# A change to a kernel

A Trainium2 kernel in raw Bass. Each change is traced through the code before it is run; then its result is given, and at the end why.

## The inputs

From the reference program:

~~~python
D_MODEL = 1024
BATCH = 1
SEQ = 256
DEPTH = 1
HQ_A = 8
HKV_A = 2
DH_A = 64
WINDOW = 128
BLOCK_A = 128
H_B = 4
DK_B = 128
DV_B = 256
GK_RANK = 16
GATE_NORMALIZER = 16.0
CHUNK_B = 64
SUB_B = 16
D_FF = 2816
CONV_W = 3
EPS = 1e-6
QA_W = HQ_A * DH_A
KVA_W = HKV_A * DH_A
QKB_W = H_B * DK_B
VB_W = H_B * DV_B
SPLITS = (QA_W, KVA_W, KVA_W, QKB_W, QKB_W, VB_W, VB_W, GK_RANK, D_MODEL, D_MODEL)
IN_W = QA_W + 2 * KVA_W + 2 * QKB_W + 2 * VB_W + GK_RANK + 2 * D_MODEL
DEPTH_2 = 2
N_EVEN = (DEPTH_2 + 1) // 2
N_ODD = DEPTH_2 // 2
POOL_WINDOWS = (2, 4, 8, 16)
POOL_GROUPS = len(POOL_WINDOWS)
POOL_GROUP_DIM = D_MODEL // POOL_GROUPS
SSM_EXPAND = 2
SSM_D_INNER = SSM_EXPAND * D_MODEL
SSM_HEAD_DIM = 64
SSM_N_HEADS = SSM_D_INNER // SSM_HEAD_DIM
SSM_N_GROUPS = 8
SSM_HEADS_PER_GROUP = SSM_N_HEADS // SSM_N_GROUPS
SSM_D_STATE = 128
SSM_CONV = 4
SSM_CHUNK = 128
SSM_BC_DIM = SSM_N_GROUPS * SSM_D_STATE
SSM_CONV_DIM = SSM_D_INNER + 2 * SSM_BC_DIM
N_EXPERTS = 8
def setup_inputs(seed=0):
    out = dict(first_inputs(seed))
    for name, value in second_inputs(seed + 1).items():
        if name != "x":
            out[name + "_2"] = value
    return out
def setup_inputs(seed=0):
    import zlib
    import numpy as np
    out = dict(_drawn_inputs(seed))
    spreads = {}
    factors = {'q_norm_g': 2.897, 'k_norm_g': 3.176, 'sinks': 9.761, 'conv_b': 2.866}
    for name, (base, spread) in spreads.items():
        noise = np.random.default_rng([zlib.crc32(name.encode()), seed]).standard_normal(out[name].shape)
        drawn = base * np.exp(spread * noise) if base else spread * noise
        out[name] = jnp.asarray(drawn.astype(out[name].dtype))
    for name, factor in factors.items():
        out[name] = (out[name] * factor).astype(out[name].dtype)
    return out
~~~

## The kernel

This version passes the check below. Parts that the changes do not touch are left out, as marked.

~~~python
import concourse.bass as bass
from concourse import mybir
from contextlib import ExitStack
F32 = mybir.dt.float32
F32R = mybir.dt.float32r
BF16 = mybir.dt.bfloat16
I32 = mybir.dt.int32
ALU = mybir.AluOpType
ACT = mybir.ActivationFunctionType
AX = mybir.AxisListType
P = 128
S = 256
T = S // P
D = 1024
DC = D // P
# ... lines 16 to 34 left out
NE, FE = 8, 3584
MAX_TASKS = NE + (2 * S - NE) // P
UC = 2048
RAW, SPL = 6, 3
WB = 512
def schedule():
    first, at = {}, 0
    for name, n in (("in", 24), ("wa", 2), ("wb", 4), ("wo", 4), ("ffn0", 33), ("pool", 1), ("ffn1", 33),
                    ("dt", 1), ("xbc", 16), ("z", 8), ("sout", 8), ("moe", 0)):
        first[name] = at
        at += n
    return first
UNIT = schedule()
# ... lines 48 to 60 left out
def block_kernel(nc, I, out, stop="all"):
    ctx = ExitStack()
    with ctx:
# ... lines 64 to 77 left out
        moe_gate_v = I["moe_w_gate_2"][0].rearrange("e (k p) n -> p e k n", p=P)
# ... lines 79 to 87 left out
        a1_hi = sb("a1_hi", [P, DC, S], F32R)
        a1_lo = sb("a1_lo", [P, DC, S], F32R)
# ... lines 90 to 99 left out
        tasks = sb("tasks", [1, 16], I32)
# ... lines 101 to 125 left out
        ps = [ctx.enter_context(nc.psum_tensor(f"ps{b}", [P, 512], F32)) for b in range(8)]
        raw_full = [sem(f"raw_full{k}") for k in range(RAW)]
        hi_done, lo_done, unit_used = sem("hi_done"), sem("lo_done"), sem("unit_used")
# ... lines 129 to 131 left out
        x_new, sq_sum, h_ready = sem("x_new"), sem("sq_sum"), sem("h_ready")
# ... lines 133 to 138 left out
            def link(self, ins):
                self.n += 1
                ins.then_inc(self.sem, 1)
                self.eng.wait_ge(self.sem, self.base * self.per + self.n)
# ... lines 143 to 149 left out
        UPD = {"mix": 4, "ffn0": 8, "pool": 12, "ffn1": 16, "ssd": 20}
        def used(u, rounds=0):
            return RAW * rounds + u + 1
        def load(sp, u, src, rounds=0, part=None):
            if u >= RAW:
                sp.wait_ge(lo_done, RAW * rounds + u - RAW + 1)
            k, n = src.shape[-2], src.shape[-1]
            dst = raw[:, u % RAW, 0:k * n].rearrange("p (k n) -> p k n", k=k) if part is None else part
            return sp.dma_start(dst, src).then_inc(raw_full[u % RAW], 16)
        LAST = [UNIT["ffn0"], UNIT["pool"], UNIT["ffn1"], UNIT["dt"], UNIT["moe"], UNIT["moe"] + 1000][level]
        def split_hi(act, u, rounds=0):
            if u >= LAST:
                return
            act.wait_ge(raw_full[u % RAW], 16 * rounds + 16 * (u // RAW + 1))
            if u >= SPL:
                act.wait_ge(unit_used, RAW * rounds + u - SPL + 1)
            nc.scalar.activation(w_hi[:, u % SPL, :], raw[:, u % RAW, :], ACT.Copy).then_inc(hi_done, 1)
        def split_lo(dve, u, rounds=0):
            if u >= LAST:
                return
            dve.wait_ge(hi_done, RAW * rounds + u + 1)
            nc.vector.tensor_tensor(w_lo[:, u % SPL, :], raw[:, u % RAW, :], w_hi[:, u % SPL, :].bitcast(F32),
                                    ALU.subtract).then_inc(lo_done, 1)
# ... lines 173 to 176 left out
        def mm_rows(pe, u, banks, rounds=0, n=WB, halves=(0, 1), turn=None):
            for half in halves:
                if turn:
                    pe.wait_ge(turn_lo, TURN[turn] + 2 * half + 2)
                pe.wait_ge(lo_done, RAW * rounds + u + half + 1)
# ... lines 182 to 188 left out
                last.then_inc(unit_used, 1)
        def mm_cols(pe, u, outs, rounds=0, n=WB, turn=None):
            for half in range(2):
                if turn:
                    pe.wait_ge(turn_lo, TURN[turn] + 2 * half + 2)
                pe.wait_ge(lo_done, RAW * rounds + u + half + 1)
# ... lines 195 to 201 left out
                last.then_inc(unit_used, 1)
        def mm_down(pe, u, src_hi, src_lo, banks, first, last_one, rounds=0, tiles=T, nk=2):
            pe.wait_ge(lo_done, RAW * rounds + u + 1)
            slot = u % SPL
            for k in range(nk):
                for t in range(tiles):
                    lh, ll = src_hi[:, k, t * P:(t + 1) * P], src_lo[:, k, t * P:(t + 1) * P]
                    for half in range(2):
                        cols = slice(k * D + half * 512, k * D + (half + 1) * 512)
                        mm = mm3(banks[2 * t + half][:, :], lh, ll, w_hi[:, slot, cols], w_lo[:, slot, cols],
                                 first and k == 0, last_one and k == nk - 1)
            mm.then_inc(unit_used, 1)
# ... lines 214 to 216 left out
        def norm_act(act, name, chain):
# ... lines 218 to 220 left out
            for t in range(T):
                if name not in ("mix", "final"):
                    act.wait_ge(x_new, 4 * n - 2 + 2 * t)
# ... lines 224 to 233 left out
        def turn_pe(pe, name, src, chunks):
            for b in range(chunks // 2):
# ... lines 236 to 238 left out
                for c in (2 * b, 2 * b + 1):
                    for t in range(T):
                        at = (c % 2) * S + t * P
# ... lines 242 to 268 left out
        def chunks_of(buf):
            def at(c, n):
                return buf[:, c, :] if n == 1 else buf[:, c:c + n, :]
            return at
        def chunks_two(b0, b1):
            def at(c, n):
# ... lines 275 to 280 left out
        AT_BANKS = ((4,), (5,), (6, 7), (4, 5))
# ... lines 282 to 287 left out
        def tiles(v):
# ... lines 289 to 327 left out
        m_sg, m_act, m_y = region(4096, 512), region(4608, 512), region(5120, D)
# ... lines 329 to 339 left out
        f_one, f_tap, f_conv, f_silu, f_mult, f_hi, f_lo, f_vec = (
            sem("f_" + k) for k in ("one", "tap", "conv", "silu", "mult", "hi", "lo", "vec"))
# ... lines 342 to 344 left out
        c_vec, c_tap, c_one, c_two, c_conv, c_silu = (sem("c_" + k) for k in ("vec", "tap", "one", "two", "conv", "silu"))
# ... lines 346 to 349 left out
        r_T, r_h, r_lg, r_m, r_e, r_g, r_rank, r_tab, r_diag, r_bc = (
            sem("r_" + k) for k in ("T", "h", "lg", "m", "e", "g", "rank", "tab", "diag", "bc"))
        m_pk, m_gather, m_ahi, m_alo, m_silu, m_mult, m_tr, m_phi, m_plo, m_y_done, m_scat = (
            sem("m_" + k) for k in ("p", "gather", "ahi", "alo", "silu", "mult", "tr", "phi", "plo", "y", "scat"))
# ... lines 354 to 356 left out
        def _(pool):
            n = [0]
            def link(ins):
                n[0] += 1
                ins.then_inc(s_const, 1)
                pool.wait_ge(s_const, n[0])
# ... lines 363 to 389 left out
            for n in range(T * LEVELS):
# ... lines 391 to 395 left out
                nc.gpsimd.tensor_tensor(to_right, right, middle, ALU.subtract).then_inc(gl_d, 1)
            pool.wait_ge(gl_a, T * LEVELS + 1)
            nc.gpsimd.tensor_tensor(g_e[:, 0], g_b[:, 0, :, P - 1:P].to_broadcast([P, HB, P]), g_b[:, 0],
                                    ALU.subtract).then_inc(gl_i, 1)
            if level >= PHASES.index("pool"):
                pool.wait_ge(x_new, UPD["mix"])
                K = Chain(pool, "band_chain")
                for g in range(4):
                    w = 2 << g
                    first, across, second = (p_band[:, g, k * P:(k + 1) * P] for k in range(3))
# ... lines 406 to 416 left out
                pool.wait_ge(x_new, UPD["ffn0"])
# ... lines 418 to 438 left out
            if level >= PHASES.index("all"):
                pool.wait_ge(x_new, UPD["ssd"])
# ... lines 441 to 444 left out
                pool.wait_ge(r_g, 1)
                n_tasks = pool.value_load(tasks[0:1, 15:16], min_val=1, max_val=MAX_TASKS)
                L = Chain(pool, "task_chain")
                with pool.Fori(0, n_tasks) as i:
                    L.again(i, 3)
                    pool.wait_ge(x_new, 4 * i + UPD["ssd"])
# ... lines 451 to 464 left out
                    nc.gpsimd.tensor_tensor(m_p, m_p, m_pt, ALU.add).then_inc(m_pk, 1)
                    L.close()
        @block.sync
        def _(sp):
# ... lines 469 to 475 left out
            with sp.Fori(1, 3) as i:
                for b in range(3):
                    for half in range(2):
                        u = u0 + 2 * b + half
                        sp.wait_ge(lo_done, RAW * i + u - RAW + 1)
                        sp.dma_start(raw[:, u % RAW, :].rearrange("p (k n) -> p k n", k=4),
                                     w_in_v[:, 4 * half:4 * half + 4, bass.ds((3 * i + b) * WB, WB)]
                                     ).then_inc(raw_full[u % RAW], 16)
# ... lines 484 to 489 left out
            def ffn(f):
                u0 = UNIT[f"ffn{f}"]
                gate, up, down = ffn_gate_v[f], ffn_up_v[f], ffn_down_v[f]
# ... lines 493 to 495 left out
                two(u0, gate, slice(0, WB))
                two(u0 + 2, up, slice(0, WB))
                with sp.Fori(0, 4) as i:
                    two(u0 + 4, gate, bass.ds(i * WB + WB, WB), i)
                    for half in range(2):
                        load(sp, u0 + 6 + half, down[:, bass.ds(4 * i + 2 * half, 2), :], i)
                    two(u0 + 8, up, bass.ds(i * WB + WB, WB), i)
                views = [raw[:, (u0 + 28 + half) % RAW, :].rearrange("p (k n) -> p k n", k=4) for half in range(2)]
                for half in range(2):
                    sp.wait_ge(lo_done, u0 + 28 + half - RAW + 1)
                    sp.dma_start(views[half][:, :, 256:512], up[:, 4 * half:4 * half + 4, 5 * WB:FF]
                                 ).then_inc(up_tail, 16)
                sp.wait_ge(up_tail, 32 * (f + 1))
                for half in range(2):
                    load(sp, u0 + 28 + half, gate[:, 4 * half:4 * half + 4, 5 * WB:FF],
                         part=views[half][:, :, 0:256])
                for k in range(3):
                    load(sp, u0 + 30 + k, down[:, 16 + 2 * k:18 + 2 * k, :])
# ... lines 514 to 519 left out
            if level >= 4:
                load(sp, UNIT["dt"], ssd_in_v[:, :, DI + XBC:DI + XBC + NH])
                u0 = UNIT["xbc"]
                with sp.Fori(0, 2) as i:
                    for b in range(3):
                        for half in range(2):
                            load(sp, u0 + 2 * b + half,
                                 ssd_in_v[:, 4 * half:4 * half + 4, bass.ds(i * 3 * WB + DI + b * WB, WB)], i)
                for b in range(6, 8):
                    for half in range(2):
                        load(sp, u0 + 2 * b + half,
                             ssd_in_v[:, 4 * half:4 * half + 4, DI + b * WB:DI + (b + 1) * WB])
                for b in range(4):
                    for half in range(2):
                        load(sp, UNIT["z"] + 2 * b + half,
                             ssd_in_v[:, 4 * half:4 * half + 4, b * WB:(b + 1) * WB])
                for k in range(8):
                    load(sp, UNIT["sout"] + k, ssd_out_v[:, 2 * k:2 * k + 2, :])
            if level >= 5:
                M0 = UNIT["moe"]
                sp.wait_ge(r_tab, 1)
                n_tasks = sp.value_load(tasks[0:1, 15:16], min_val=1, max_val=MAX_TASKS)
                def moe_load(u, src, rounds):
                    sp.wait_ge(lo_done, RAW * rounds + (M0 + u - RAW + 1))
                    sp.dma_start(raw[:, (M0 + u) % RAW, :].rearrange("p (k n) -> p k n", k=src.shape[-2]),
                                 src).then_inc(raw_full[(M0 + u) % RAW], 16)
                with sp.Fori(0, n_tasks) as i:
                    e = sp.value_load(tasks[0:1, bass.ds(i, 1)], min_val=0, max_val=NE - 1)
                    def two(u, src, cols, rounds):
                        for half in range(2):
                            moe_load(u + half, src[:, bass.ds(e, 1), 4 * half:4 * half + 4, cols]
                                     .rearrange("p a k n -> p (a k) n"), rounds)
                    def down(u, k0, rounds):
                        for half in range(2):
                            moe_load(u + half, moe_down_v[:, bass.ds(e, 1), bass.ds(k0 + 2 * half, 2), :]
                                     .rearrange("p a k n -> p (a k) n"), rounds)
                    two(0, moe_gate_v, slice(0, WB), 7 * i)
                    two(2, moe_up_v, slice(0, WB), 7 * i)
                    with sp.Fori(1, 7) as j:
                        n = 7 * i + j - 1
                        two(4, moe_gate_v, bass.ds(j * WB, WB), n)
# ... lines 561 to 568 stand in the diff
            else:
                sp.wait_ge(fin_done, 1)
                sp.dma_start(out_v, fin_o).then_inc(s_out, 16)
            sp.wait_ge(s_out, 16)
        @block.scalar
        def _(act):
            C = Chain(act, "act_chain")
            def row(group, at, src):
                act.dma_start(vrow[at:at + src.shape[0], group, :], src).then_inc(s_vrow, 16)
# ... lines 578 to 585 left out
            for at, name in ((V_QG, "q_norm_g"), (V_KG, "k_norm_g")):
                for half in range(2):
                    act.dma_start(vrow[at:at + 1, 0, half * DH:(half + 1) * DH], I[name]).then_inc(s_vrow, 16)
# ... lines 589 to 608 left out
            for u in range(2):
                split_hi(act, u0 + u)
            def in_block(b, rounds, cols, n=WB):
                for u in (u0 + 2 * b + 2, u0 + 2 * b + 3):
                    split_hi(act, u, rounds)
                act.wait_ge(unit_used, used(u0 + 2 * b + 1, rounds))
                nc.scalar.activation(z[:, 0, cols], ps[2 * (b % 3)][:, 0:n], ACT.Copy).then_inc(z_act, 1)
            with act.Fori(0, 2) as i:
                for b in range(3):
                    in_block(b, i, bass.ds(i * 3 * WB + b * WB, WB))
# ... lines 619 to 639 left out
            for v in range(12, 24):
# ... lines 641 to 660 left out
                if v % 2:
                    b = v // 2
                    n = min(WB, IN_W - b * WB)
                    act.wait_ge(unit_used, used(u0 + v))
                    nc.scalar.activation(z[:, 0, b * WB:b * WB + n], ps[2 * (b % 2)][:, 0:n], ACT.Copy).then_inc(z_act, 1)
            act.wait_ge(z_dve, 12)
            nc.scalar.activation(z[:, :, C_RB:C_RB + VB], z[:, :, C_RB:C_RB + VB], ACT.Silu).then_inc(gl_r, 1)
# ... lines 668 to 707 left out
            def ffn(f):
# ... lines 709 to 718 left out
                def step(us, rounds, gate_unit, i, nf=4, dst=0, hi=True):
                    split_hi(act, us[0], rounds)
                    split_hi(act, us[1], rounds)
                    act.wait_ge(unit_used, used(gate_unit, rounds))
# ... lines 723 to 727 left out
                    if f == 0:
                        act.wait_ge(f_conv, i + 1)
                        nc.scalar.activation(f_sg[:, 0:nf, :], f_acc[:, 0:nf, :], ACT.Silu).then_inc(f_silu, 1)
# ... lines 731 to 738 left out
                    nc.scalar.activation(a1_hi[:, dst:dst + nf, :], f_p[:, 0:nf, :], ACT.Copy).then_inc(f_hi, 1)
# ... lines 740 to 753 left out
            if level >= 4:
# ... lines 755 to 765 left out
                def conv_block(b, rounds, blk, chunk):
                    split_hi(act, X0 + 2 * b + 3, rounds)
                    act.wait_ge(unit_used, used(X0 + 2 * b + 1, rounds))
# ... lines 769 to 775 left out
                    split_hi(act, X0 + 2 * b + 4, rounds)
                    act.wait_ge(c_conv, blk + 1)
                    nc.scalar.activation(chunk, c_acc, ACT.Silu).then_inc(c_silu, 1)
                    act.wait_ge(c_silu, blk + 1)
                with act.Fori(0, 2) as i:
# ... lines 781 to 790 left out
                for b in range(4):
                    split_hi(act, Z0 + 2 * b + 3)
                    split_hi(act, Z0 + 2 * b + 4)
                    act.wait_ge(unit_used, used(Z0 + 2 * b + 1))
                    for t in range(T):
                        last = nc.scalar.activation(zs[:, t, b * WB:(b + 1) * WB], ps[4 + 2 * (b % 2) + t][:, :], ACT.Silu)
# ... lines 797 to 816 left out
                turn_act(act, "y", chunks_two(a0_hi, a1_hi), 2 * DC, lambda c: V_GN + c)
                for u in range(3, 8):
                    split_hi(act, O0 + u)
            if level >= 5:
                M0 = UNIT["moe"]
# ... lines 822 to 833 left out
                                                ps[2 + k][:, :].rearrange("p (a s) -> p a s", a=2), ACT.Copy)
                last.then_inc(r_g, 1)
                split_hi(act, M0)
                split_hi(act, M0 + 1)
                def tokens_hi(i):
                    act.wait_ge(m_gather, i + 1)
                    for b in range(2):
                        for c in range(4 * b, 4 * b + 4):
                            last = nc.scalar.activation(a0_hi[:, c, 0:P], ps[6 + b][:, (c % 4) * P:(c % 4 + 1) * P],
                                                        ACT.Copy, scale=vec[:, V_MOE + c:V_MOE + c + 1])
                        last.then_inc(m_ahi, 1)
                def product_hi(n):
# ... lines 846 to 880 stand in the diff
            C = Chain(dve, "dve_chain")
            norm_dve(dve, "mix", C)
            dve.wait_ge(s_vec, 1)
            turn_dve(dve, "mix", chunks_of(a0_hi), chunks_of(a0_lo), DC, lambda c: V_MIX + c)
            u0 = UNIT["in"]
            for u in range(2):
                split_lo(dve, u0 + u)
            def in_block(b, rounds, cols, n=WB):
                for u in (u0 + 2 * b + 2, u0 + 2 * b + 3):
                    split_lo(dve, u, rounds)
                dve.wait_ge(unit_used, used(u0 + 2 * b + 1, rounds))
                nc.vector.tensor_copy(z[:, 1, cols], ps[2 * (b % 3) + 1][:, 0:n]).then_inc(z_dve, 1)
            with dve.Fori(0, 2) as i:
                for b in range(3):
                    in_block(b, i, bass.ds(i * 3 * WB + b * WB, WB))
# ... lines 896 to 908 left out
            def at_maximum(step):
# ... lines 910 to 912 left out
                for i, bank in enumerate(AT_BANKS[step]):
                    last = nc.vector.tensor_tensor(
                        at_s[step][:, i * 512:(i + 1) * 512].rearrange("p (c k) -> p c k", c=per),
                        ps[bank][:, :].rearrange("p (c k) -> p c k", c=per), bcast(amask[:, S - w:S], 1, per), ALU.add)
# ... lines 917 to 921 left out
                nc.vector.tensor_tensor(at_sink[step], sinks[:, 4 * j:4 * j + 4], at_neg[step],
                                        ALU.add).then_inc(at_m, 1)
            def at_divide(t):
                dve.wait_ge(at_o, 2 * t + 2)
                rs = stat[:, 8 + 8 * t:16 + 8 * t]
                C.link(nc.vector.tensor_tensor(rs, rs, stat[:, 40 + 8 * t:48 + 8 * t], ALU.add))
# ... lines 928 to 935 left out
            nc.vector.tensor_reduce(stat[:, 8:28].rearrange("p (t h) -> p t h", t=T),
                                    at_sq.rearrange("p t (h d) -> p t h d", d=DH), AX.X, ALU.add).then_inc(at_ss, 1)
            for v in range(12, 24):
                split_lo(dve, u0 + v + 2)
# ... lines 940 to 954 left out
                if v % 2:
                    b = v // 2
                    n = min(WB, IN_W - b * WB)
                    dve.wait_ge(unit_used, used(u0 + v))
                    nc.vector.tensor_copy(z[:, 1, b * WB:b * WB + n], ps[2 * (b % 2) + 1][:, 0:n]).then_inc(z_dve, 1)
# ... lines 960 to 1012 left out
            dve.wait_ge(unit_used, used(u0 + 1))
# ... lines 1014 to 1021 left out
            dve.wait_ge(unit_used, used(UNIT["wb"] + 3))
            for t in range(T):
                for half in range(2):
                    at = slice(half * 512, (half + 1) * 512)
# ... lines 1026 to 1032 left out
            def update(u_last):
                dve.wait_ge(unit_used, used(u_last))
                for t in range(T):
                    for half in range(2):
                        at = slice(half * 512, (half + 1) * 512)
                        nc.vector.tensor_tensor(x[:, t, at], x[:, t, at], ps[4 + 2 * t + half][:, :],
                                                ALU.add).then_inc(x_new, 1)
            update(UNIT["wo"] + 3)
            def ffn(f):
# ... lines 1042 to 1045 left out
                def step(us, rounds, up_unit, i, nf=4, dst=0):
# ... lines 1047 to 1072 left out
                    dve.wait_ge(unit_used, used(up_unit, rounds))
# ... lines 1074 to 1078 left out
                    nc.vector.tensor_tensor(a1_lo[:, dst:dst + nf, :], f_p[:, 0:nf, :],
                                            a1_hi[:, dst:dst + nf, :].bitcast(F32), ALU.subtract).then_inc(f_lo, 1)
# ... lines 1081 to 1089 left out
            if level >= 2:
# ... lines 1091 to 1097 left out
                nc.vector.tensor_tensor(p_band[:, :, 0:P], p_band[:, :, 0:P], bcast(ident, 1, 4),
                                        ALU.subtract).then_inc(pl_ready, 1)
# ... lines 1100 to 1103 left out
                dve.wait_ge(unit_used, used(UNIT["pool"]))
                for t in range(T):
                    for half in range(2):
                        at = slice(half * 512, (half + 1) * 512)
                        o = p_tmp[:, (2 * t + half) * 512:(2 * t + half + 1) * 512]
                        C.link(nc.vector.tensor_tensor(o, ps[4 + 2 * t + half][:, :], p_scale[:, at], ALU.mult))
                        nc.vector.tensor_tensor(x[:, t, at], x[:, t, at], o, ALU.add).then_inc(x_new, 1)
            if level >= 3:
                ffn(1)
            if level >= 4:
# ... lines 1114 to 1117 left out
                dve.wait_ge(unit_used, used(D0))
                nc.vector.tensor_tensor(lgt.rearrange("p (t h) -> p t h", t=T),
                                        ps[6][:, 0:T * NH].rearrange("p (t h) -> p t h", t=T),
                                        bcast(dt_bias, 1, T), ALU.add).then_inc(sd_y, 1)
# ... lines 1122 to 1159 left out
                nc.vector.tensor_tensor(tend, ps[7][:, 64:128], acs, ALU.subtract).then_inc(sd_te, 1)
# ... lines 1161 to 1166 left out
                def accumulate(k):
# ... lines 1168 to 1175 left out
                    last = nc.vector.tensor_tensor(xv, xv, ps[4 + k % 2][:, 0:256].rearrange("p (r e) -> p r e", r=HPG),
                                                   ALU.add)
                    if t:
                        C.link(last)
                        last = nc.vector.tensor_tensor(xv, xv, before, ALU.add)
# ... lines 1181 to 1200 left out
                turn_dve(dve, "y", chunks_two(a0_hi, a1_hi), chunks_two(a0_lo, a1_lo), 2 * DC, lambda c: V_GN + c)
                for u in range(3, 8):
                    split_lo(dve, O0 + u)
                update(O0 + 7)
            if level >= 5:
                M0 = UNIT["moe"]
                norm_dve(dve, "moe", C)
                R = [m_rt[:, k, :] for k in range(20)]
                R3 = [v.rearrange("p (t e) -> p t e", t=T) for v in R]
                lg, eq, oh1, l2, oh2, sl, pr, fc_ = R3[0:8]
                iota_e = iota_row[:, 0:NE]
                iota_b, m1, m2, i1, i2 = R[8][:, 0:NE], R[9][:, 0:T], R[10][:, 0:T], R[11][:, 0:T], R[12][:, 0:T]
                pos = [R[13][:, 0:T], R[13][:, T:2 * T]]
                gate = [R[14][:, 0:T], R[14][:, T:2 * T]]
                nb, end, start = R[15][:, 0:NE], R[16][:, 0:NE], R[17][:, 0:NE]
# ... lines 1216 to 1218 left out
                C.link(nc.vector.tensor_copy(R[0], ps[4][:, 0:T * NE]))
                C.link(nc.vector.tensor_scalar(iota_b, iota_e, 64.0, None, ALU.add))
                for src, mx, idx, oh in ((lg, m1, i1, oh1), (l2, m2, i2, oh2)):
                    C.link(nc.vector.tensor_reduce(mx, src, AX.X, ALU.max))
                    C.link(nc.vector.tensor_tensor(eq, src, bcast(mx, 2, NE), ALU.is_equal))
                    for t in range(T):
                        last = nc.vector.scalar_tensor_tensor(fc_[:, t], eq[:, t], -64.0, iota_b, ALU.mult, ALU.add)
                    C.link(last)
                    C.link(nc.vector.tensor_reduce(idx, fc_, AX.X, ALU.min))
                    C.link(nc.vector.tensor_tensor(oh, bcast(iota_e, 1, T), bcast(idx, 2, NE), ALU.is_equal))
                    if oh is oh1:
                        C.link(nc.vector.scalar_tensor_tensor(R[3], R[2], -3e38, R[0], ALU.mult, ALU.add))
                C.link(nc.vector.tensor_tensor(R[5], R[2], R[4], ALU.add))
                nc.vector.tensor_tensor(e21, m2, m1, ALU.subtract).then_inc(r_m, 1)
                dve.wait_ge(r_e, 1)
                C.link(nc.vector.tensor_scalar(gate[0], e21, 1.0, None, ALU.add))
# ... lines 1235 to 1237 left out
                count = ps[5][:, 2 * NE:3 * NE]
                C.link(nc.vector.tensor_scalar(nb, count, 0.5, None, ALU.is_gt))
                C.link(nc.vector.tensor_scalar(start, count, P + 0.5, None, ALU.is_gt))
                C.link(nc.vector.tensor_tensor(nb, nb, start, ALU.add))
                C.link(nc.vector.tensor_tensor_scan(end, ones[:, 0:NE], nb, 0.0, ALU.mult, ALU.add))
                C.link(nc.vector.tensor_tensor(start, end, nb, ALU.subtract))
                C.link(nc.vector.tensor_scalar(start, start, float(P), -1.0, ALU.mult, ALU.add))
                C.link(nc.vector.tensor_tensor(m_sg[0:1, 0:16 * NE].rearrange("p (i e) -> p i e", e=NE),
                                               bcast(end[0:1, :], 1, 16), bcast(iota_row[0:1, 0:16], 2, NE),
                                               ALU.is_le))
                C.link(nc.vector.tensor_reduce(m_sg[0:1, 256:272], m_sg[0:1, 0:16 * NE].rearrange("p (i e) -> p i e", e=NE),
# ... lines 1249 to 1254 stand in the diff
                C.link(last)
                for c, oh in enumerate((oh1, oh2)):
                    C.link(nc.vector.tensor_tensor(pr, oh, sl, ALU.mult))
                    C.link(nc.vector.tensor_reduce(pos[c], pr, AX.X, ALU.add))
                for n, v in enumerate(pos + gate):
                    for t in range(T):
                        last = nc.vector.tensor_scalar(m_y[:, (2 * n + t) % 8 * P:((2 * n + t) % 8 + 1) * P], ident,
                                                       v[:, t:t + 1], None, ALU.mult)
                last.then_inc(r_diag, 1)
                nc.vector.tensor_scalar(m_128, iota_col, 0.0, float(P), ALU.mult, ALU.add)
                C.link(nc.vector.tensor_copy(slot_id, iota_col))
                split_lo(dve, M0)
                split_lo(dve, M0 + 1)
# ... lines 1268 to 1271 left out
                        last = nc.vector.tensor_scalar(m_p[:, t, :], iota_row, pos[1][:, t:t + 1], None, ALU.is_equal)
                    return last
                def pick_sum():
                    return nc.vector.tensor_tensor(m_p, m_p, m_pt, ALU.add)
                def tokens_lo(i):
                    for b in range(2):
                        dve.wait_ge(m_ahi, 2 * i + b + 1)
                        for c in range(4 * b, 4 * b + 4):
                            last = nc.vector.scalar_tensor_tensor(
                                a0_lo[:, c, 0:P], ps[6 + b][:, (c % 4) * P:(c % 4 + 1) * P],
                                vec[:, V_MOE + c:V_MOE + c + 1], a0_hi[:, c, 0:P].bitcast(F32), ALU.mult, ALU.subtract)
                    last.then_inc(m_alo, 1)
                def product_lo(n):
                    dve.wait_ge(m_phi, n + 1)
                    nc.vector.tensor_tensor(a1_lo[:, 0:4, 0:P], ps[0][:, :].rearrange("p (c s) -> p c s", c=4),
                                            a1_hi[:, 0:4, 0:P].bitcast(F32), ALU.subtract).then_inc(m_plo, 1)
                def product(n, up_used):
                    dve.wait_ge(m_silu, n + 1)
                    dve.wait_ge(unit_used, up_used)
                    nc.vector.tensor_tensor(m_act, m_sg, ps[3][:, :], ALU.mult).then_inc(m_mult, 1)
                C.link(pick())
                pick_sum().then_inc(m_pk, 1)
# ... lines 1294 to 1307 stand in the diff
                        product_lo(n - 1)
                        for u in range(2, 6):
# ... lines 1310 to 1325 stand in the diff
                    last = nc.vector.scalar_tensor_tensor(fin_o[:, t, :], x[:, t, :], rstd[:, t:t + 1], fin_w,
                                                          ALU.mult, ALU.mult)
                last.then_inc(fin_done, 1)
        @block.tensor
        def _(pe):
            pe.wait_ge(s_const, N_CONST)
            pe.wait_ge(s_vrow, 16 * 17)
            nc.tensor.transpose(ps[7][:, 0:VA_N], vrow[0:VA_N, 0, :], ident[0:VA_N, 0:VA_N])
# ... lines 1334 to 1344 left out
            def at_turn():
# ... lines 1346 to 1348 left out
                for c in range(5):
                    for t in range(T):
                        at = (c % 2) * S + t * P
                        last = nc.tensor.transpose(ps[4 + c // 2][:, at:at + P], at_qn[:, t, c * P:(c + 1) * P], ident)
                last.then_inc(at_T, 1)
            def at_scores(step):
                t, j, w = step // 2, step % 2, at_width(step)
                rowsj = slice(j * DH, (j + 1) * DH)
# ... lines 1357 to 1360 left out
                for c in range(4):
                    bank, at = AT_BANKS[step][c * w // 512], c * w % 512
                    last = nc.tensor.matmul(ps[bank][:, at:at + w],
# ... lines 1364 to 1384 left out
            for v in range(12, 24):
# ... lines 1386 to 1389 left out
                mm_rows(pe, u0 + 2 * b, ps[2 * (b % 2):2 * (b % 2) + 2], 0, min(WB, IN_W - b * WB), (v % 2,))
# ... lines 1391 to 1477 left out
            def ffn(f):
# ... lines 1479 to 1482 left out
                def down(u, i, first, last, rounds=0):
                    if first is not None:
                        pe.wait_ge(f_lo, 6 * f + i + 1)
                    mm_down(pe, u, a1_hi[:, 0:2], a1_lo[:, 0:2], ps[4:8], first is True, False, rounds)
                    mm_down(pe, u + 1, a1_hi[:, 2:4], a1_lo[:, 2:4], ps[4:8], False, False, rounds)
# ... lines 1488 to 1491 left out
                def body(i, rounds, first):
                    gate_free(i + 1)
                    mm_cols(pe, u0 + 4, gate, rounds)
                    down(u0 + 6, i, first, False, rounds)
                    pe.wait_ge(f_mult, 6 * f + i + 1)
                    mm_cols(pe, u0 + 8, up, rounds)
# ... lines 1498 to 1508 left out
            if level >= 2:
                pe.wait_ge(h_ready, 3)
                pe.wait_ge(pl_ready, 1)
                for g in range(4):
                    for c in (2 * g, 2 * g + 1):
                        at = (c % 2) * S
# ... lines 1515 to 1530 left out
                last.then_inc(unit_used, 1)
            if level >= 3:
                ffn(1)
            if level >= 4:
# ... lines 1535 to 1537 left out
                pe.wait_ge(turn_lo, TURN["ssd"] + 4)
# ... lines 1539 to 1545 left out
                last.then_inc(unit_used, 1)
# ... lines 1547 to 1613 left out
                for k in range(8):
                    pe.wait_ge(turn_lo, TURN["y"] + k + 1)
                    hi, lo = (a0_hi, a0_lo) if k < 4 else (a1_hi, a1_lo)
                    at = slice(2 * (k % 4), 2 * (k % 4) + 2)
                    mm_down(pe, O0 + k, hi[:, at], lo[:, at], ps[4:8], k == 0, k == 7)
            if level >= 5:
                M0 = UNIT["moe"]
                pe.wait_ge(h_ready, 6)
                for b in range(4):
                    for c in (2 * b, 2 * b + 1):
                        for t in range(T):
                            at = (c % 2) * S + t * P
                            last = nc.tensor.transpose(ps[b][:, at:at + P], h[:, t, c * P:(c + 1) * P], ident)
                    last.then_inc(r_T, 1)
                pe.wait_ge(r_h, 4)
                for t in range(T):
                    for c in range(DC):
                        last = nc.tensor.matmul(ps[4][:, t * NE:(t + 1) * NE], m_hT[:, c, t * P:(t + 1) * P], wr[:, c, :],
# ... lines 1632 to 1635 left out
                nc.tensor.matmul(ps[5][:, 0:NE], upper, sel[:, 0:NE], start=True, stop=True)
                nc.tensor.matmul(ps[5][:, NE:2 * NE], upper, sel[:, NE:2 * NE], start=True, stop=False)
                nc.tensor.matmul(ps[5][:, NE:2 * NE], ones, sel[:, 0:NE], start=False, stop=True)
                nc.tensor.matmul(ps[5][:, 2 * NE:3 * NE], ones, sel[:, 0:NE], start=True, stop=False)
                nc.tensor.matmul(ps[5][:, 2 * NE:3 * NE], ones, sel[:, NE:2 * NE], start=False,
# ... lines 1641 to 1647 left out
                def gather(i):
                    pe.wait_ge(m_pk, i + 1)
                    for c in range(DC):
                        for t in range(T):
                            last = nc.tensor.matmul(ps[6 + c // 4][:, (c % 4) * P:(c % 4 + 1) * P],
                                                    h[:, t, c * P:(c + 1) * P], m_p[:, t, :],
                                                    start=(t == 0), stop=(t == T - 1))
                    last.then_inc(m_gather, 1)
                def project(u, bank, rounds):
                    for half in range(2):
                        pe.wait_ge(lo_done, RAW * rounds + (M0 + u + half + 1))
                        slot = (M0 + u + half) % SPL
                        for k in range(4):
                            kc = 4 * half + k
                            cols = slice(k * WB, (k + 1) * WB)
                            last = mm3(bank[:, :], a0_hi[:, kc, 0:P], a0_lo[:, kc, 0:P], w_hi[:, slot, cols],
                                       w_lo[:, slot, cols], kc == 0, kc == DC - 1)
                        last.then_inc(unit_used, 1)
                def turn_product(n):
                    pe.wait_ge(m_mult, n + 1)
                    for c in range(4):
                        last = nc.tensor.transpose(ps[0][:, c * P:(c + 1) * P], m_act[:, c * P:(c + 1) * P], ident)
                    last.then_inc(m_tr, 1)
                def down(u, n, rounds, first, last):
                    pe.wait_ge(m_plo, n + 1)
# ... lines 1673 to 1701 stand in the diff
                        for half in range(2):
# ... lines 1703 to 1708 stand in the diff
        "pool_scale_2", "dense_norm_w_2", "dense_w_gate_2", "dense_w_up_2", "dense_w_down_2", "ssd_norm_w_2",
        "ssd_w_in_2", "ssd_conv_w_2", "ssd_conv_b_2", "ssd_dt_bias_2", "ssd_a_log_2", "ssd_d_2",
        "ssd_gate_norm_w_2", "ssd_w_out_2", "moe_norm_w_2", "moe_w_router_2", "moe_w_gate_2", "moe_w_up_2",
        "moe_w_down_2", "final_norm_w_2"]
def kernel(**inputs):
    import numpy as _np
    import concourse.bacc as _bacc
    from concourse import mybir as _mybir
    from concourse.bass_utils import run_bass_kernel_spmd as _run
# ... lines 1718 to 1727 left out
~~~

## The check

Each version is built for the chip and then run in the instruction-level simulator with its race detector on. The run must end, and the outputs must be finite and agree with the reference within bounds. A version can fail by a data race, a semaphore race, a deadlock, NaN or inf, wrong values, a read of memory that it has not written, or a refusal by the build. The simulator fills memory that was never written with NaN and refuses most reads of bytes that still belong to an earlier tile.

## Change 1, to the kernel above

~~~diff
--- before.py
+++ after.py
@@ -561,8 +561,6 @@
                         two(6, moe_up_v, bass.ds(j * WB, WB), n)
                         down(8, j * 4 - 4, n)
                     down(4, 24, 7 * i + 6)
-                for u in range(2):
-                    moe_load(u, moe_gate_v[:, 0, 4 * u:4 * u + 4, 0:WB], 7 * n_tasks)
             if level < 5:
                 sp.wait_ge(x_new, 4 * (level + 1))
                 sp.dma_start(out_v, x[:, :, :]).then_inc(s_out, 16)
@@ -846,35 +844,50 @@
                     act.wait_ge(m_tr, n + 1)
                     nc.scalar.activation(a1_hi[:, 0:4, 0:P], ps[0][:, :].rearrange("p (c s) -> p c s", c=4),
                                          ACT.Copy).then_inc(m_phi, 1)
-                tokens_hi(0)
-                n_tasks = act.value_load(tasks[0:1, 15:16], min_val=1, max_val=MAX_TASKS)
-                with act.Fori(0, n_tasks) as i:
-                    split_hi(act, M0 + 2, 7 * i)
-                    split_hi(act, M0 + 3, 7 * i)
-                    act.wait_ge(unit_used, used(M0 + 1, 7 * i))
+                def silu():
                     nc.scalar.activation(m_sg, ps[2][:, :], ACT.Silu).then_inc(m_silu, 1)
-                    split_hi(act, M0 + 4, 7 * i)
-                    split_hi(act, M0 + 5, 7 * i)
-                    with act.Fori(1, 7) as j:
-                        n = 7 * i + j
-                        split_hi(act, M0, n)
-                        split_hi(act, M0 + 1, n)
-                        act.wait_ge(unit_used, RAW * n + M0)
-                        act.wait_ge(m_mult, n)
-                        nc.scalar.activation(m_sg, ps[2][:, :], ACT.Silu).then_inc(m_silu, 1)
-                        product_hi(n - 1)
+                def gate_up_hi(n):
+                    split_hi(act, M0, n)
+                    split_hi(act, M0 + 1, n)
+                    act.wait_ge(unit_used, RAW * n + M0)
+                    act.wait_ge(m_mult, n)
+                    silu()
+                    product_hi(n - 1)
+                def task_hi(i, more):
+                    with act.Fori(1, 6) as j:
+                        gate_up_hi(7 * i + j)
                         for u in range(2, 6):
-                            split_hi(act, M0 + u, n)
+                            split_hi(act, M0 + u, 7 * i + j)
                     n = 7 * i + 6
-                    tokens_hi(i + 1)
+                    gate_up_hi(n)
+                    for u in range(2, 5):
+                        split_hi(act, M0 + u, n)
+                    if more:
+                        tokens_hi(i + 1)
                     product_hi(n)
-                    split_hi(act, M0, n + 1)
-                    split_hi(act, M0 + 1, n + 1)
+                    split_hi(act, M0 + 5, n)
+                    if more:
+                        split_hi(act, M0, n + 1)
+                        split_hi(act, M0 + 1, n + 1)
                     act.wait_ge(unit_used, RAW * n + (M0 + 6))
                     for k in range(2):
                         last = nc.scalar.activation(m_y[:, k * 512:(k + 1) * 512], ps[4 + k][:, :], ACT.Copy)
                     last.then_inc(m_y_done, 1)
-                act.wait_ge(x_new, 4 * n_tasks + UPD["ssd"])
+                def first_silu(n):
+                    split_hi(act, M0 + 2, n)
+                    split_hi(act, M0 + 3, n)
+                    act.wait_ge(unit_used, used(M0 + 1, n))
+                    silu()
+                    split_hi(act, M0 + 4, n)
+                    split_hi(act, M0 + 5, n)
+                tokens_hi(0)
+                n_last = act.value_load(tasks[0:1, 14:15], min_val=1, max_val=MAX_TASKS - 1)
+                first_silu(0)
+                with act.Fori(0, n_last) as i:
+                    task_hi(i, True)
+                    first_silu(7 * i + 7)
+                task_hi(n_last, False)
+                act.wait_ge(x_new, 4 * n_last + (UPD["ssd"] + 4))
                 norm_act(act, "final", C)
         @block.vector
         def _(dve):
@@ -1249,6 +1262,7 @@
                                                AX.X, ALU.add))
                 C.link(nc.vector.tensor_scalar(m_sg[0:1, 256:272], m_sg[0:1, 256:272], NE - 1.0, None, ALU.min))
                 C.link(nc.vector.tensor_copy(m_sg[0:1, 271:272], end[0:1, NE - 1:NE]))
+                C.link(nc.vector.tensor_scalar(m_sg[0:1, 270:271], end[0:1, NE - 1:NE], -1.0, None, ALU.add))
                 nc.vector.tensor_copy(tasks[0:1, :], m_sg[0:1, 256:272]).then_inc(r_tab, 1)
                 for t in range(T):
                     last = nc.vector.tensor_tensor(sl[:, t], ps[5][:, t * NE:(t + 1) * NE], start, ALU.add)
@@ -1294,14 +1308,9 @@
                 dve.wait_ge(m_pk, 1)
                 tokens_lo(0)
                 dve.wait_ge(r_g, 1)
-                n_tasks = dve.value_load(tasks[0:1, 15:16], min_val=1, max_val=MAX_TASKS)
-                with dve.Fori(0, n_tasks) as i:
-                    split_lo(dve, M0 + 2, 7 * i)
-                    split_lo(dve, M0 + 3, 7 * i)
-                    split_lo(dve, M0 + 4, 7 * i)
-                    split_lo(dve, M0 + 5, 7 * i)
-                    product(7 * i, used(M0 + 3, 7 * i))
-                    with dve.Fori(1, 7) as j:
+                n_last = dve.value_load(tasks[0:1, 14:15], min_val=1, max_val=MAX_TASKS - 1)
+                def task_lo(i, more):
+                    with dve.Fori(1, 6) as j:
                         n = 7 * i + j
                         split_lo(dve, M0, n)
                         split_lo(dve, M0 + 1, n)
@@ -1310,16 +1319,37 @@
                             split_lo(dve, M0 + u, n)
                         product(n, used(M0 + 1, n))
                     n = 7 * i + 6
-                    tokens_lo(i + 1)
+                    split_lo(dve, M0, n)
+                    split_lo(dve, M0 + 1, n)
+                    product_lo(n - 1)
+                    split_lo(dve, M0 + 2, n)
+                    split_lo(dve, M0 + 3, n)
+                    product(n, used(M0 + 1, n))
+                    split_lo(dve, M0 + 4, n)
                     product_lo(n)
-                    split_lo(dve, M0, n + 1)
-                    split_lo(dve, M0 + 1, n + 1)
+                    if more:
+                        tokens_lo(i + 1)
+                    split_lo(dve, M0 + 5, n)
+                def scatter_add(i):
                     dve.wait_ge(m_scat, i + 1)
                     for t in range(T):
                         for half in range(2):
                             at = slice(half * 512, (half + 1) * 512)
                             nc.vector.tensor_tensor(x[:, t, at], x[:, t, at], ps[SCAT[2 * t + half]][:, :],
                                                     ALU.add).then_inc(x_new, 1)
+                for u in range(2, 6):
+                    split_lo(dve, M0 + u)
+                product(0, used(M0 + 3))
+                with dve.Fori(0, n_last) as i:
+                    task_lo(i, True)
+                    n = 7 * i + 7
+                    for u in range(5):
+                        split_lo(dve, M0 + u, n)
+                    scatter_add(i)
+                    split_lo(dve, M0 + 5, n)
+                    product(n, used(M0 + 3, n))
+                task_lo(n_last, False)
+                scatter_add(n_last)
                 norm_dve(dve, "final", C)
                 dve.wait_ge(pool_in, 32)
                 for t in range(T):
@@ -1673,29 +1703,30 @@
                     for half in range(2):
                         mm_down(pe, M0 + u + half, a1_hi[:, 2 * half:2 * half + 2], a1_lo[:, 2 * half:2 * half + 2],
                                 ps[4:6], first and half == 0, last and half == 1, rounds, tiles=1)
-                gather(0)
-                pe.wait_ge(r_g, 1)
-                pe.wait_ge(r_tab, 1)
-                n_tasks = pe.value_load(tasks[0:1, 15:16], min_val=1, max_val=MAX_TASKS)
-                with pe.Fori(0, n_tasks) as i:
-                    pe.wait_ge(m_alo, i + 1)
-                    project(0, ps[2], 7 * i)
-                    project(2, ps[3], 7 * i)
+                def body(n, first):
+                    pe.wait_ge(m_silu, n)
+                    project(4 - RAW, ps[2], n)
+                    turn_product(n - 1)
+                    project(6 - RAW, ps[3], n)
+                    down(8 - RAW, n - 1, n, first, False)
+                def task(i, more):
                     pe.wait_ge(x_new, 4 * i + UPD["ssd"])
-                    def body(n, first):
-                        pe.wait_ge(m_silu, n)
-                        project(4 - RAW, ps[2], n)
-                        turn_product(n - 1)
-                        project(6 - RAW, ps[3], n)
-                        down(8 - RAW, n - 1, n, first, False)
                     body(7 * i + 1, True)
-                    gather(i + 1)
-                    with pe.Fori(2, 7) as j:
+                    with pe.Fori(2, 6) as j:
                         body(7 * i + j, False)
                     n = 7 * i + 6
+                    pe.wait_ge(m_silu, n)
+                    project(4 - RAW, ps[2], n)
+                    if more:
+                        gather(i + 1)
+                    turn_product(n - 1)
+                    project(6 - RAW, ps[3], n)
+                    pe.wait_ge(m_plo, n)
+                    mm_down(pe, M0 + 8 - RAW, a1_hi[:, 0:2], a1_lo[:, 0:2], ps[4:6], False, False, n, tiles=1)
                     turn_product(n)
+                    mm_down(pe, M0 + 9 - RAW, a1_hi[:, 2:4], a1_lo[:, 2:4], ps[4:6], False, False, n, tiles=1)
                     down(4, n, n, False, True)
-                    pe.wait_ge(m_alo, i + 2)
+                def scatter(i):
                     pe.wait_ge(m_y_done, i + 1)
                     pe.wait_ge(m_pk, i + 2)
                     for t in range(T):
@@ -1703,6 +1734,21 @@
                             last = nc.tensor.matmul(ps[SCAT[2 * t + half]][:, :], m_gt[:, t * P:(t + 1) * P],
                                                     m_y[:, half * 512:(half + 1) * 512], start=True, stop=True)
                     last.then_inc(m_scat, 1)
+                gather(0)
+                pe.wait_ge(r_g, 1)
+                pe.wait_ge(r_tab, 1)
+                n_last = pe.value_load(tasks[0:1, 14:15], min_val=1, max_val=MAX_TASKS - 1)
+                pe.wait_ge(m_alo, 1)
+                project(0, ps[2], 0)
+                project(2, ps[3], 0)
+                with pe.Fori(0, n_last) as i:
+                    task(i, True)
+                    pe.wait_ge(m_alo, i + 2)
+                    project(0, ps[2], 7 * i + 7)
+                    scatter(i)
+                    project(2, ps[3], 7 * i + 7)
+                task(n_last, False)
+                scatter(n_last)
 STOP = "all"
 _INS = ["x", "ln_mix_g", "w_in", "q_norm_g", "k_norm_g", "sinks", "w_gk_up", "b_gk", "gla_norm_g", "w_branch_a",
         "w_branch_b", "w_out", "ln_ffn_g", "w_ffn_in", "conv_w", "conv_b", "w_ffn_out", "pool_norm_w_2", "pool_w_2",
~~~

### Trace

1. Hunks in order.
 - SP: the two trailing `moe_load` calls at round `7 * n_tasks` go (`raw`, `raw_full`).
 - ACT: the loop becomes `gate_up_hi`, `task_hi` and `first_silu`. It loops `n_last` times and then peels the last task; `tokens_hi(i + 1)` moves before `product_hi(n)`, with `split_hi(M0 + 5)` after it. Touched: `w_hi`, `m_sg`, `a0_hi`, `a1_hi`, `m_y`, `ps[0,2,4,5,6,7]`.
 - DVE table: `m_sg[0:1, 270:271]` = end - 1, so `tasks[14]` is the task count less one.
 - DVE loop: peeled likewise. Written: `w_lo`, `m_act`, `a1_lo`, `a0_lo`, `x`.
 - PE: the j = 6 body is written out, with `gather(i + 1)` after the gate and `turn_product(n)` between two `mm_down` calls. The next task's projections surround `scatter(i)`.

2. Unit numbers. Summing `schedule()` gives M0 = 24+2+4+4+33+1+33+1+16+8+8 = 134. SP loads 4 + 36 + 2 = 42 units per task, seven rounds of six. In round n = 7i+j, units 0,1 are up j, units 2,3 are down for product n-1, and units 4,5 are gate j+1, or the final down when j = 6. PE consumes -2,-1 (gate), 0,1, 2,3 and at last 4,5 of round 7i+6. That order is kept.

3. Are the removed loads still wanted? They were units 0,1 of round 7·n_tasks. `task_hi(n_last, False)` skips `split_hi(act, M0, n + 1)`, and DVE and PE run no unit of that round. No wait is left behind.

4. The count. There are 512 picks and eight experts, so at least 4 tasks and at most MAX_TASKS = 8 + 504//128 = 11. `n_last` is therefore 3 to 10, inside `min_val=1, max_val=MAX_TASKS - 1`. Column 14 is clear of expert indices 0..10. `m_sg[..270]` is written after the clamp over 256:272 through `C.link`, and before the copy to `tasks`, whose `r_tab` follows. PE waits for `r_tab` itself; ACT and DVE load after the `m_gather` and `r_g` chain. PE's part after `r_tab` is ordered. ACT's `tokens_hi(0)` precedes its load as it did before. The lines that feed `m_pk` for ACT are partly left out.

5. Does `tokens_hi(i + 1)` overwrite `a0_hi` while the up projection reads it? Take i = 0, n = 6. PE runs `project(4 - RAW, ps[2], 6)`, `gather(1)`, then `project(6 - RAW, ps[3], 6)`, which reads `a0_hi` and `a0_lo`. ACT first does `split_hi(act, M0 + 4, 6)`, whose wait is `unit_used >= 36 + 138 - 3 + 1 = 172`. Units up to 171 are 36+134+1, so both up units are complete. `a0_hi` is free, and `tokens_lo` follows `m_ahi`.

6. Does j = 6 block? ACT's split 4 needs up units 0,1. PE's need only lo 0,1, `m_pk >= 2` and `m_mult >= 6`; DVE's product(5) gave the last. DVE product(6) needs `m_silu >= 7` and `unit_used >= used(M0 + 1, 6)` = 172, both met. PE `turn_product(6)` then passes, ACT `product_hi(6)` passes, and DVE `product_lo(6)` follows. Split 5 needs unit 2 used (173), which PE has given. ACT's split of the next unit 1 needs unit 4 used, and PE's `down(4, ...)` supplies it after `m_plo >= 7`. No cycle appears.

7. Which data does the second down half read in j = 6? PE issues, with n = 6:
 `pe.wait_ge(m_plo, n)`
 `mm_down(pe, M0 + 8 - RAW, a1_hi[:, 0:2], a1_lo[:, 0:2], ...)`
 `turn_product(n)`
 `mm_down(pe, M0 + 9 - RAW, a1_hi[:, 2:4], a1_lo[:, 2:4], ...)`
 The last reads product 5 from `a1_hi[:, 2:4]` and `a1_lo[:, 2:4]`. `turn_product(6)` ends with `last.then_inc(m_tr, 1)`, so `m_tr` reaches 7 before that second `mm_down` has begun.

8. Who writes `a1_hi` on `m_tr >= 7`? ACT `product_hi(6)`: `act.wait_ge(m_tr, n + 1)`, then `nc.scalar.activation(a1_hi[:, 0:4, 0:P], ps[0]...)`. All four chunks are written, 2 and 3 included. Does an earlier ACT wait cover unit 3 of round 6, that is `unit_used >= 36 + 134 + 4 = 174`? The largest before `product_hi(6)` is split 4's 172. `tokens_hi(1)` waits for `m_gather >= 2`, given before the downs. `split_hi(M0 + 5)` would wait for only 173 and comes afterwards. Nothing orders the ACT write after the PE reads.

9. The same question for `a1_lo`. DVE does `split_lo(M0 + 4, 6)` (hi_done only), then `product_lo(6)` after `m_phi >= 7`, and writes `a1_lo[:, 0:4, 0:P]`. Its largest `unit_used` wait is 172 as well, so this write is unordered too.

10. Was the old order covered? In `body`, `turn_product(n - 1)` came after both halves of the previous down, and the final `turn_product(n)` after `down(8 - RAW, ...)`. By the Trainium skill's TensorE page, matmuls complete in program order, so `m_tr` then implied that every reader of `a1` had finished. The new position removes that implication for the second half only. `mm_down` with `tiles=1`, `nk=2` issues four `mm3` groups of 512 columns, which is microseconds of reading against a semaphore hop for ACT.

11. Other places. `ps[0]`: `turn_product(6)` overwrites it after `m_plo >= 6`, so its readers are done. `first_silu` rewrites `m_sg` after `m_tr >= 7`, which follows `m_mult`. `scatter(i)` waits for `m_y_done` and follows `m_alo >= i + 2`; `SCAT` is left out, so its banks against `ps[2]` cannot be checked. DVE `scatter_add(i)` needs only `m_scat`, and its splits 0..4 need units 0,1 of `project(0)`, which precedes the scatter; this does not block.

12. Weighing. The unordered pair sits in every task's j = 6, first in task 0: PE reads of `a1_hi[:, 2:4]` against ACT's `product_hi(6)`, and `a1_lo[:, 2:4]` against `product_lo(6)`. No printed wait separates them on any schedule. Wrong values could also follow, but the detector should meet the conflict first. The forecast is a data race on SBUF `a1_hi`.

Verdict before the run: it fails with a data race (chance of passing: 4 in 100).

### Result

The version failed with a data race.

~~~text
RaceCondition: Single-core race (core 0)
WRITE(a1_hi) without proper synchronization with prior op READ(a1_hi) which is PE instruction #5819, but this WRITE is only synchronized with PE instructions through #5814.
Prior Instruction I-8975 :  PE Matmult out=[dt.float32@ps5_set:[[512, 128], [1, 512]]] in=[dt.float32r@w_lo_set+4608:[[6144, 128], [1, 512]], dt.float32r@a1_hi_set+512:[[2048, 128], [1, 128]]] start_tensor_calc=False stop_tensor_calc=False tile_size=(128, 128) tile_position=(0, 0) 
Current Instruction I-2048 : ACT Activation wait:S[m_tr]>=R[Activation_tmp_2045] out=[dt.float32r@a1_hi_set:[[2048, 128], [256, 4], [1, 128]]] in=[dt.float32@ps0_set:[[512, 128], [1, 512]], 0, 1, 0] func=ActivationFunctionType.Copy  update:S[m_phi]++1
~~~

## Trying a fix

Steps 7 to 9 found it: ACT's `product_hi` write, after `m_tr`, is covered only through PE #5814; PE #5819 still reads `a1_hi` at 512, chunk 2. The write needs unit `M0 + 3` used; waiting on ACT also covers `product_lo` through `m_phi`, keeping the early transpose.

~~~diff
--- before.py
+++ after.py
@@ -865,4 +865,5 @@
                     if more:
                         tokens_hi(i + 1)
+                    act.wait_ge(unit_used, used(M0 + 3, n))
                     product_hi(n)
                     split_hi(act, M0 + 5, n)
~~~

For n = 6 the wait is 36 + 137 + 1 = 174, the count after the second `mm_down`. ACT then writes `a1_hi` after all its readers, and DVE's `a1_lo` write follows `m_phi`. PE reaches 174 with splits 0 to 3 only, so no cycle appears. The banks in `SCAT`, left out, remain the chief risk of a hidden second fault; the `x_new` and `m_alo` waits likely cover them. Chance of passing: 88 in 100.

The patched version passed the check.

The run confirms that the added wait ends the reported race and blocks nothing in the simulator; the patched version was not run on a chip. This cures the fault: ACT waits for the last reader, and the early transpose stays. It gives up the overlap of `product_hi(n)` with the second `mm_down`. Separate chunks of `a1_hi` and `a1_lo` for product 6 should keep that too. The forecast's remark on `SCAT` was a guess at left-out lines.

## Why change 1 failed

The deciding rule comes from the code and the message: a semaphore covers only the PE work up to its increment. Before the change `turn_product(n)` stood after both halves, so `m_tr` covered every reader of the earlier product.

A chip would be exposed too: the Trainium skill's architecture page says that engines run in parallel and that unsynced access to the same memory is a real hazard. Wrong numbers there: not run.

The trace in hindsight. The forecast was right, and by the real cause; steps 7 and 8 decided it. Recounted, M0 = 134, 42 units a task and 11 tasks at most all hold, as do ACT's largest wait of 172 and the 174 that the second half needs. One detail of step 1 is false: `tokens_hi(i + 1)` already stood before `product_hi(n)` in the old ACT code, and on DVE the order was swapped, with `tokens_lo(i + 1)` now after `product_lo(n)`. The verdict does not rest on it.

The second pair, `a1_lo` in step 9, is not in the message and stays likely from the code. The patched version orders it too, since DVE waits for `m_phi`, which ACT raises after the new wait. No run tested that pair alone. Steps 4 and 11 rest partly on left-out lines (the `m_pk` path, `SCAT`). The pass shows no fault there in the simulator, but settles nothing about the chip. The microseconds in step 10 rest on `mm3`, which is left out, and do not matter to the missing order.

To carry over. When an instruction that carries an increment is moved ahead of other work on its engine, list every buffer that the waiter of that semaphore reads or writes. Check whether the work now behind the increment reads or writes one that the waiter overwrites, or writes one that it reads, with no other wait to order the two.
